# A change to a kernel

A Trainium2 kernel in Tile for eight cores. Each change is traced through the code before it is run; then its result is given, and at the end why.

## The inputs

From the reference program:

~~~python
D_MODEL = 1024
BATCH = 1
SEQ = 512
DEPTH = 1
HEAD_DIM = 64
NSA_HEADS = 8
NSA_KV_GROUPS = 2
NSA_REP = NSA_HEADS // NSA_KV_GROUPS
SB_HEADS = 8
CMP_BLOCK = 32
CMP_STRIDE = 16
CMP_HIDDEN = 2 * HEAD_DIM
SEL_BLOCK = 64
SEL_TOPK = 8
WINDOW = 512
Q_BLOCK = 128
SEL_Q_CHUNK = 64
D_FF = -(-8 * D_MODEL // (3 * 256)) * 256
RMS_EPS = 1e-6
NEG_INF = -1e30
FORCE_PRIORITY = 1e4
ATTN_SCALE = 1.0 / math.sqrt(HEAD_DIM)
NSA_Q_DIM = NSA_HEADS * HEAD_DIM
NSA_KV_DIM = 6 * NSA_KV_GROUPS * HEAD_DIM
NSA_GATE_DIM = 3 * NSA_HEADS
SB_QKV_DIM = 3 * SB_HEADS * HEAD_DIM
MERGE_DIM = 2 * D_MODEL
D_IN = NSA_Q_DIM + NSA_KV_DIM + NSA_GATE_DIM + SB_QKV_DIM + MERGE_DIM
IN_SPLITS = (NSA_Q_DIM, NSA_Q_DIM + NSA_KV_DIM, NSA_Q_DIM + NSA_KV_DIM + NSA_GATE_DIM,
             NSA_Q_DIM + NSA_KV_DIM + NSA_GATE_DIM + SB_QKV_DIM)
kernel_name = "hybrid_nsa_stickbreaking_gated_block"
_drawn_inputs = setup_float32
def setup_float32(seed: int = 0) -> dict:
    key = jax.random.key(0)
    ks = jax.random.split(key, 20)
    def dense(k, shape, fan_in):
        return jax.random.normal(k, shape, jnp.float32) * (fan_in ** -0.5)
    def gain(k, shape):
        return 1.0 + 0.05 * jax.random.normal(k, shape, jnp.float32)
    L = DEPTH
    cmp_in = CMP_BLOCK * HEAD_DIM
    return {
        "x": jax.random.normal(ks[0], (BATCH, SEQ, D_MODEL), jnp.float32),
        "c": jax.random.normal(ks[1], (BATCH, D_MODEL), jnp.float32),
        "w_ada": dense(ks[2], (L, D_MODEL, 6 * D_MODEL), D_MODEL),
        "b_ada": 0.02 * jax.random.normal(ks[3], (L, 6 * D_MODEL), jnp.float32),
        "norm_mix_g": gain(ks[4], (L, D_MODEL)),
        "w_in": dense(ks[5], (L, D_MODEL, D_IN), D_MODEL),
        "cmp_pos_k": 0.02 * jax.random.normal(ks[6], (L, CMP_BLOCK, HEAD_DIM), jnp.float32),
        "cmp_w1_k": dense(ks[7], (L, cmp_in, CMP_HIDDEN), cmp_in),
        "cmp_w2_k": dense(ks[8], (L, CMP_HIDDEN, HEAD_DIM), CMP_HIDDEN),
        "cmp_pos_v": 0.02 * jax.random.normal(ks[9], (L, CMP_BLOCK, HEAD_DIM), jnp.float32),
        "cmp_w1_v": dense(ks[10], (L, cmp_in, CMP_HIDDEN), cmp_in),
        "cmp_w2_v": dense(ks[11], (L, CMP_HIDDEN, HEAD_DIM), CMP_HIDDEN),
        "w_proj_a": dense(ks[12], (L, NSA_Q_DIM, D_MODEL), NSA_Q_DIM),
        "w_proj_b": dense(ks[13], (L, SB_HEADS * HEAD_DIM, D_MODEL), SB_HEADS * HEAD_DIM),
        "w_out": dense(ks[14], (L, D_MODEL, D_MODEL), D_MODEL),
        "norm_ffn_g": gain(ks[15], (L, D_MODEL)),
        "w_ffn_gate": dense(ks[16], (L, D_MODEL, D_FF), D_MODEL),
        "w_ffn_up": dense(ks[17], (L, D_MODEL, D_FF), D_MODEL),
        "w_ffn_down": dense(ks[18], (L, D_FF, D_MODEL), D_FF),
        "norm_final_g": gain(ks[19], (D_MODEL,)),
    }
def setup_float32(seed=0):
    import zlib
    import numpy as np
    out = dict(_drawn_inputs(seed))
    spreads = {}
    factors = {'cmp_pos_k': 174.793, 'cmp_pos_v': 28.519}
    for name, (base, spread) in spreads.items():
        noise = np.random.default_rng([zlib.crc32(name.encode()), seed]).standard_normal(out[name].shape)
        drawn = base * np.exp(spread * noise) if base else spread * noise
        out[name] = __import__('jax').numpy.asarray(drawn.astype(out[name].dtype))
    for name, factor in factors.items():
        out[name] = (out[name] * factor).astype(out[name].dtype)
    return out
def setup_inputs():
    return {k: jnp.asarray(v).astype(jnp.bfloat16) for k, v in setup_float32(0).items()}
~~~

## The kernel

This version passes the check below.

~~~python
import numpy as np
import ml_dtypes
import concourse.bass as bass
from concourse import mybir
BF = mybir.dt.bfloat16
F32 = mybir.dt.float32
ACT = mybir.ActivationFunctionType
ALU = mybir.AluOpType
AX = mybir.AxisListType
GROUPS = [list(range(8))]
NEG = -1e30
CORES = ("core_a", "core_b", "hbm")
def input_shard_spec():
    return {
        "c": (None, CORES),
        "w_ada": (None, CORES, None),
        "w_ffn_gate": (None, None, CORES),
        "w_ffn_up": (None, None, CORES),
        "w_ffn_down": (None, CORES, None),
    }
def _tables():
    p = np.arange(128)[:, None]
    f = np.arange(128)[None, :]
    causal = np.where(f <= p, 0.0, NEG).astype(np.float32)
    strict = np.where(p < f, 0.0, NEG).astype(np.float32)
    ntri = -(p > f).astype(np.float32)
    t = p[:, :, None] + 128 * np.arange(4)[None, :, None]
    end = 16 * np.arange(31)[None, None, :] + 31
    cmask = np.where(t >= end, 0.0, NEG).reshape(128, 124).astype(np.float32)
    rowok = (t[:, :, 0] >= 31).astype(np.float32)
    const = np.concatenate([causal, strict, ntri, cmask, rowok], 1)
    slope = 2.0 ** -(np.arange(8) + 1.0)
    rows = np.concatenate([np.arange(512) - 256.0, 16 * np.arange(31) + 31 - 256.0, [0.0]])
    alibi = slope[:, None] * rows[None, :]
    return const.astype(ml_dtypes.bfloat16), alibi.astype(ml_dtypes.bfloat16)
def kernel(tc, ins, outs):
    nc = tc.nc
    const_np, alibi_np = _tables()
    const_d = nc.inline_tensor(const_np, name="const_tab")
    alibi_d = nc.inline_tensor(alibi_np, name="alibi_tab")
    with tc.sbuf_pool(name="sb", bufs=1) as sb, tc.sbuf_pool(name="wk", bufs=3) as wk, tc.psum_pool(
        name="ps", bufs=8
    ) as pp, tc.manual_schedule(engines={mybir.EngineType.PE, mybir.EngineType.Activation}):
        _body(tc, ins, outs, const_d, alibi_d, sb, wk, pp)
def _body(tc, ins, outs, const_d, alibi_d, sb, wk, pp):
    nc = tc.nc
    V, S, T, G = nc.vector, nc.scalar, nc.tensor, nc.gpsimd
    ld = nc.sync.dma_start
    def ps(shape, dt=F32):
        return pp.tile(shape, dt, name="ps", tag="ps")
    def T_(shape, dt, name, tag=None):
        return sb.tile(shape, dt, name=name, tag=tag or name)
    ccol = T_([128, 1], BF, "ccol")
    ld(out=ccol[:], in_=ins["c"][0].unsqueeze(1))
    wa = T_([128, 6144], BF, "wa")
    ld(out=wa[:, 0:2048], in_=ins["w_ada"][0, :, 0:2048])
    x_sb = T_([128, 4, 1024], BF, "x_sb")
    for i in range(4):
        ld(out=x_sb[:, i, :], in_=ins["x"][0, i * 128:(i + 1) * 128, :])
    rows = T_([72, 128], BF, "rows")
    S.dma_start(out=rows[0:48, :], in_=ins["b_ada"][0].rearrange("(k p) -> k p", p=128))
    S.dma_start(out=rows[48:56, :], in_=ins["norm_mix_g"][0].rearrange("(k p) -> k p", p=128))
    pid = nc.sync.partition_id()
    grp = pid // 4
    W_in = ins["w_in"][0].rearrange("(k p) n -> p k n", p=128)
    wT = T_([128, 8, 704], BF, "wT")
    wV = T_([128, 8, 195], BF, "wV")
    def kv(i):
        return 512 + i * 128 + grp * 64
    def win(dst, off, n):
        ld(out=dst, in_=W_in[:, :, bass.ds(off, n)])
    SBO = 1304
    win(wT[:, :, 0:64], pid * 64, 64)
    win(wT[:, :, 64:128], pid * 64 + SBO, 64)
    win(wT[:, :, 128:192], kv(0), 64)
    win(wT[:, :, 192:256], pid * 64 + SBO + 512, 64)
    const = T_([128, 512], BF, "const")
    S.dma_start(out=const[:], in_=const_d[:, :])
    win(wV[:, :, 128:192], pid * 64 + SBO + 1024, 64)
    win(wV[:, :, 0:64], kv(3), 64)
    win(wV[:, :, 64:128], kv(5), 64)
    win(wV[:, :, 192:195], pid * 3 + 1280, 3)
    win(wT[:, :, 256:320], kv(2), 64)
    win(wT[:, :, 320:384], kv(4), 64)
    ksel = T_([65, 512], BF, "ksel")
    kwin = T_([65, 512], BF, "kwin")
    kc = T_([65, 32], BF, "kc")
    ld(out=ksel[64:65, :], in_=alibi_d[bass.ds(pid, 1), 0:512])
    ld(out=kwin[64:65, :], in_=alibi_d[bass.ds(pid, 1), 0:512])
    ld(out=kc[64:65, :], in_=alibi_d[bass.ds(pid, 1), 512:544])
    win(wT[:, :, 384:448], kv(1), 64)
    ld(out=rows[56:64, :], in_=ins["norm_ffn_g"][0].rearrange("(k p) -> k p", p=128))
    ld(out=rows[64:72, :], in_=ins["norm_final_g"].rearrange("(k p) -> k p", p=128))
    w1 = T_([128, 2, 16, 128], BF, "w1")
    w2 = T_([128, 2, 64], BF, "w2")
    posr = T_([32, 128], BF, "posr")
    for j, n in enumerate(("k", "v")):
        ld(out=posr[16 * j:16 * j + 16, :], in_=ins["cmp_pos_" + n][0].rearrange("(k l) d -> k (l d)", l=2))
        ld(out=w1[:, j], in_=ins["cmp_w1_" + n][0].rearrange("(k p) n -> p k n", p=128))
        ld(out=w2[:, j], in_=ins["cmp_w2_" + n][0])
    win(wT[:, :, 448:704], pid * 256 + 2840, 256)
    xo = T_([64, 1024], BF, "xo")
    ld(out=xo[:], in_=ins["x"][0, bass.ds(pid * 64, 64), :])
    wp = T_([128, 8, 1024], BF, "wp")
    for hh in range(2):
        for r0, nm in ((0, "w_proj_a"), (64, "w_proj_b")):
            ld(
                out=wp[r0:r0 + 64, 4 * hh:4 * hh + 4],
                in_=ins[nm][0, 256 * hh:256 * hh + 256].rearrange("(h p) n -> p h n", p=64),
            )
    ld(out=wa[:, 2048:6144], in_=ins["w_ada"][0, :, 2048:6144])
    wo = T_([128, 8, 1024], BF, "wo")
    for kk in range(4):
        ld(out=wo[:, 2 * kk:2 * kk + 2], in_=ins["w_out"][0, 256 * kk:256 * kk + 256].rearrange("(k p) n -> p k n", p=128))
    wg = T_([128, 8, 352], BF, "wg")
    wu = T_([128, 8, 352], BF, "wu")
    wd = T_([128, 3, 1024], BF, "wd")
    for hh in range(2):
        for w, nm in ((wg, "w_ffn_gate"), (wu, "w_ffn_up")):
            ld(out=w[:, 4 * hh:4 * hh + 4], in_=ins[nm][0, 512 * hh:512 * hh + 512].rearrange("(k p) n -> p k n", p=128))
    ld(out=wd[:, 0:2], in_=ins["w_ffn_down"][0, 0:256].rearrange("(k p) n -> p k n", p=128))
    ld(out=wd[0:96, 2], in_=ins["w_ffn_down"][0, 256:352])
    causal = const[:, 0:128]
    strict = const[:, 128:256]
    ntri = const[:, 256:384]
    cmask = const[:, 384:508]
    rowok = const[:, 508:512]
    onesb = T_([128, 128], BF, "onesb")
    G.memset(onesb[:], 1.0)
    ident_t = T_([128, 128], BF, "ident")
    G.affine_select(
        ident_t[:], onesb[:], pattern=[[1, 128]], compare_op=ALU.is_equal, fill=0.0, base=0, channel_multiplier=-1
    )
    ident = ident_t[:]
    nones = T_([128, 128], BF, "nones")
    G.memset(nones[:], -1.0)
    zer = T_([128, 64], BF, "zer")
    G.memset(zer[:], 0.0)
    eps = T_([128, 1], F32, "eps")
    V.memset(eps[:], 1e-6)
    half = T_([128, 4], F32, "half")
    V.memset(half[:], -0.5)
    qa = T_([65, 512], BF, "qa")
    V.memset(qa[64:65, :], 1.0)
    cth = T_([128, 1], F32, "cth")
    S.activation(cth[:], ccol[:], ACT.Tanh, scale=0.5)
    csi = T_([128, 1], F32, "csi")
    V.scalar_tensor_tensor(csi[:], cth[:], 1.0, ccol[:], op0=ALU.add, op1=ALU.mult)
    csb = T_([128, 1], BF, "csb")
    V.tensor_scalar_mul(csb[:], csi[:], 0.5)
    def mod_partial(t0, n, name):
        mp = ps([128, n])
        for j in range(n):
            T.matmul(mp[:, j:j + 1], lhsT=wa[:, (t0 + j) * 128:(t0 + j + 1) * 128], rhs=csb[:], start=True, stop=True)
        m = T_([128, n], F32, name + "m")
        V.tensor_copy(m[:], mp[:])
        M = T_([128, 8, n], F32, name + "g")
        with tc.collective(replica_groups=GROUPS, shared_outs=[M[:]], sems=1) as cc:
            inc = cc.remote_dma_broadcast_einops(M[:], m[:], remote_sem=cc.sems[0], repeat="R p f -> S p R f")
            cc.wait_inc(cc.sems[0], inc, acquire=[M[:]])
        return M
    def mod_sum(M, t0, n, name):
        o = T_([128, n], F32, name)
        V.tensor_reduce(o[:], M[:].rearrange("p r f -> p f r"), axis=AX.X, op=ALU.add)
        V.tensor_tensor(o[:], o[:], bcol[:, t0:t0 + n], op=ALU.add)
        return o
    M1g = mod_partial(0, 16, "M1")
    cps = ps([128, 56], BF)
    T.transpose(cps[:], rows[0:56, :], ident[0:56, 0:56])
    bcol = T_([128, 56], F32, "bcol")
    V.tensor_copy(bcol[:], cps[:])
    ms = T_([128, 4], F32, "ms")
    rstd = T_([128, 4], F32, "rstd")
    xn = T_([128, 4, 1024], BF, "xn")
    pts = [ps([128, 2, 512], BF) for _ in range(4)]
    for i in range(4):
        junk = wk.tile([128, 1024], BF, name="junk", bufs=2)
        S.activation(junk[:], x_sb[:, i, :], ACT.Square, accum_out=ms[:, i:i + 1])
        V.tensor_scalar(ms[:, i:i + 1], ms[:, i:i + 1], 1.0 / 1024, 1e-6, op0=ALU.mult, op1=ALU.add)
        G.tensor_tensor(rstd[:, i:i + 1], ms[:, i:i + 1], half[:, 0:1], op=ALU.pow)
        V.tensor_scalar_mul(xn[:, i, :], x_sb[:, i, :], rstd[:, i:i + 1])
        for k in range(8):
            T.transpose(pts[k // 2][:, k % 2, i * 128:(i + 1) * 128], xn[:, i, k * 128:(k + 1) * 128], ident)
    M1 = mod_sum(M1g, 0, 16, "M1")
    gs1 = T_([128, 8], F32, "gs1")
    V.scalar_tensor_tensor(gs1[:], M1[:, 8:16], 1.0, bcol[:, 48:56], op0=ALU.add, op1=ALU.mult)
    hT = T_([128, 8, 512], BF, "hT")
    for kk in range(4):
        k = 2 * kk
        pt = pts[kk]
        V.tensor_scalar(hT[:, k, :], pt[:, 0, :], gs1[:, k:k + 1], M1[:, k:k + 1], op0=ALU.mult, op1=ALU.add)
        S.activation(hT[:, k + 1, :], pt[:, 1, :], ACT.Identity, scale=gs1[:, k + 1:k + 2], bias=M1[:, k + 1:k + 2])
    def projT(c0, n=128):
        o = ps([128, 512])
        for k in range(8):
            T.matmul(o[0:n, :], lhsT=wT[:, k, c0:c0 + n], rhs=hT[:, k, :], start=(k == 0), stop=(k == 7))
        return o
    sbq = T_([128, 512], BF, "sbq")
    sbk = T_([128, 512], BF, "sbk")
    KV2 = [T_([128, 8, 34], BF, f"KV2{j}") for j in range(2)]
    o = projT(0)
    V.tensor_scalar_mul(qa[0:64, :], o[0:64, :], 0.125)
    S.activation(sbq[64:128, :], o[64:128, :], ACT.Copy, scale=0.125)
    def cmp_in(j, o):
        v = o[0:64, :].rearrange("p (m l two) -> p l m two", l=8, two=2)
        V.tensor_copy(KV2[j][0:64, :, 0:32], v[:, :, :, 0])
        V.tensor_copy(KV2[j][64:128, :, 0:32], v[:, :, :, 1])
    o = projT(128)
    S.copy(sbk[64:128, :], o[64:128, :])
    cmp_in(0, o)
    sp = T_([128, 4, 512], BF, "sp")
    ls = T_([128, 4, 512], BF, "ls")
    aT = T_([128, 4, 512], BF, "aT")
    for j in (3, 2, 1, 0):
        q0 = 128 * j
        z = ps([128, 512])
        T.matmul(z[:, q0:], lhsT=sbk[64:128, q0:q0 + 128], rhs=sbq[64:128, q0:], start=True, stop=False)
        T.matmul(z[:, q0:q0 + 128], lhsT=ident, rhs=strict, start=False, stop=True)
        S.activation(sp[:, j, q0:], z[:, q0:], ACT.Softplus)
        V.tensor_tensor(ls[:, j, q0:], z[:, q0:], sp[:, j, q0:], op=ALU.subtract)
    vtok = T_([128, 4, 192], BF, "vtok")
    gat = T_([128, 4, 3], F32, "gat")
    vps = []
    for ii in range(2):
        o = ps([128, 2, 195])
        for i2 in range(2):
            i = 2 * ii + i2
            for k in range(8):
                T.matmul(
                    o[:, i2, :], lhsT=hT[:, k, i * 128:(i + 1) * 128], rhs=wV[:, k, :], start=(k == 0), stop=(k == 7)
                )
        V.tensor_copy(vtok[:, 2 * ii:2 * ii + 2, :], o[:, :, 0:192])
        vps.append(o)
    o = projT(256)
    V.tensor_copy(ksel[0:64, :], o[0:64, :])
    S.copy(kwin[0:64, :], o[64:128, :])
    for ii in range(2):
        S.activation(gat[:, 2 * ii:2 * ii + 2, :], vps[ii][:, :, 192:195], ACT.Tanh, scale=0.5)
    V.tensor_scalar(gat[:], gat[:], 0.5, 0.5, op0=ALU.mult, op1=ALU.add)
    V.tensor_tensor(gat[:, :, 0], gat[:, :, 0], rowok, op=ALU.mult)
    po = ps([128, 512])
    T.matmul(po[0:64, :], lhsT=zer[:], rhs=hT[:, 0, :], start=True, stop=False, skip_group_check=True)
    def sb_L(j):
        q0 = 128 * j
        L = ps([128, 512])
        T.matmul(L[:, q0:], lhsT=ident, rhs=ls[:, j, q0:], start=True, stop=False)
        T.matmul(L[:, q0:], lhsT=ntri, rhs=sp[:, j, q0:], start=False, stop=(j == 3))
        for jj in range(j + 1, 4):
            T.matmul(L[:, 128 * jj:], lhsT=nones[:], rhs=sp[:, jj, 128 * jj:], start=False, stop=(jj == 3))
        S.activation(aT[:, j, q0:], L[:, q0:], ACT.Exp)
    def sb_pv(j):
        T.matmul(
            po[64:128, 128 * j:], lhsT=vtok[:, j, 128:192], rhs=aT[:, j, 128 * j:],
            start=(j == 0), stop=(j == 3), skip_group_check=True,
        )
    tiles = [(b, i) for i in (3, 2, 1, 0) for b in range(2)]
    nmx = T_([128, 2, 4], F32, "nmx")
    den = T_([128, 2, 4], F32, "den")
    rec = T_([128, 2, 4], F32, "rec")
    pbuf, xbuf = {}, {}
    def att_s(t):
        b, i = tiles[t]
        n = 128 * (i + 1)
        s = ps([128, 512])
        T.matmul(s[:, 0:n], lhsT=qa[:, i * 128:(i + 1) * 128], rhs=(ksel, kwin)[b][:, 0:n], start=True, stop=False)
        T.matmul(s[:, n - 128:n], lhsT=ident, rhs=causal, start=False, stop=True)
        V.tensor_reduce(nmx[:, b, i:i + 1], s[:, 0:n], axis=AX.X, op=ALU.max, negate=True)
        p = wk.tile([128, 512], BF, name="p")
        S.activation(p[:, 0:n], s[:, 0:n], ACT.Exp, bias=nmx[:, b, i:i + 1], accum_out=den[:, b, i:i + 1])
        V.reciprocal(rec[:, b, i:i + 1], den[:, b, i:i + 1])
        V.tensor_scalar(
            p[:, 0:n], p[:, 0:n], rec[:, b, i:i + 1], gat[:, i, 1 + b:2 + b], op0=ALU.mult, op1=ALU.mult
        )
        pbuf[t] = p
    def att_x(t):
        b, i = tiles[t]
        pt = ps([128, 512], BF)
        for j in range(i + 1):
            T.transpose(pt[:, j * 128:(j + 1) * 128], pbuf[t][:, j * 128:(j + 1) * 128], ident)
        x = wk.tile([128, 512], BF, name="pT")
        V.tensor_copy(x[:, 0:128 * (i + 1)], pt[:, 0:128 * (i + 1)])
        xbuf[t] = x
    def att_p(t):
        b, i = tiles[t]
        for j in range(i + 1):
            T.matmul(
                po[0:64, i * 128:(i + 1) * 128], lhsT=vtok[:, j, 64 * b:64 * b + 64],
                rhs=xbuf[t][:, j * 128:(j + 1) * 128], start=False, stop=False, skip_group_check=True,
            )
    sb_L(3)
    sb_L(2)
    o = projT(384, 64)
    cmp_in(1, o)
    sb_L(1)
    att_s(0)
    sb_L(0)
    att_s(1)
    pc = ps([128, 32], BF)
    T.transpose(pc[:], posr[:], ident[0:32, 0:32])
    for j in range(2):
        V.tensor_copy(KV2[j][:, :, 32:34], pc[:, 16 * j:16 * j + 16].rearrange("p (h l) -> p l h", h=2))
    att_s(2)
    hid = ps([128, 2, 33])
    for j in range(2):
        for l in range(16):
            hi = l // 8
            T.matmul(
                hid[:, j, :], lhsT=w1[:, j, l, :], rhs=KV2[j][:, l % 8, hi:hi + 33], start=(l == 0), stop=(l == 15)
            )
    hx = T_([128, 2, 31], F32, "hx")
    pb = T_([128, 2], F32, "pb")
    V.tensor_copy(pb[:], hid[:, :, 32])
    for j in range(2):
        V.tensor_scalar_add(hx[:, j, :], hid[:, j, 0:31], pb[:, j:j + 1])
    hu = T_([128, 2, 31], F32, "hu")
    G.tensor_tensor(hu[:], hx[:], hx[:], op=ALU.mult)
    G.tensor_scalar(hu[:], hu[:], 0.044715, 1.0, op0=ALU.mult, op1=ALU.add)
    G.tensor_tensor(hu[:], hu[:], hx[:], op=ALU.mult)
    att_x(0)
    att_s(3)
    S.activation(hu[:], hu[:], ACT.Tanh, scale=0.7978845608028654)
    V.scalar_tensor_tensor(hu[:], hu[:], 1.0, hx[:], op0=ALU.add, op1=ALU.mult)
    hg = T_([128, 2, 31], BF, "hg")
    V.tensor_scalar_mul(hg[:], hu[:], 0.5)
    mth = T_([128, 2, 512], BF, "mth")
    o = projT(448)
    S.activation(mth[:, 0, :], o[:], ACT.Tanh, scale=0.5)
    att_x(1)
    att_p(0)
    att_s(4)
    kcp = ps([128, 31])
    T.matmul(kcp[0:64, :], lhsT=w2[:, 0, :], rhs=hg[:, 0, :], start=True, stop=True)
    V.tensor_copy(kc[0:64, 0:31], kcp[0:64, :])
    vcp = ps([128, 64])
    T.matmul(vcp[0:31, :], lhsT=hg[:, 1, :], rhs=w2[:, 1, :], start=True, stop=True)
    vc = T_([31, 64], BF, "vc")
    V.tensor_copy(vc[:], vcp[0:31, :])
    att_x(2)
    att_p(1)
    att_s(5)
    sc = ps([128, 4, 31])
    T.matmul(
        sc[:].rearrange("p a b -> p (a b)"), lhsT=ident, rhs=cmask, start=True, stop=False, skip_group_check=True
    )
    for i in range(4):
        T.matmul(
            sc[:, i, :], lhsT=qa[:, i * 128:(i + 1) * 128], rhs=kc[:, 0:31], start=False, stop=(i == 3),
            skip_group_check=True,
        )
    cmx = T_([128, 4], F32, "cmx")
    V.tensor_reduce(cmx[:], sc[:], axis=AX.X, op=ALU.max)
    cs = T_([128, 4, 31], F32, "cs")
    V.tensor_tensor(cs[:], sc[:], cmx[:].unsqueeze(2).to_broadcast([128, 4, 31]), op=ALU.subtract)
    S.activation(cs[:], cs[:], ACT.Exp)
    cden = T_([128, 4], F32, "cden")
    V.tensor_reduce(cden[:], cs[:], axis=AX.X, op=ALU.add)
    V.reciprocal(cden[:], cden[:])
    V.tensor_tensor(cden[:], cden[:], gat[:, :, 0], op=ALU.mult)
    cp = T_([128, 4, 31], BF, "cp")
    V.tensor_tensor(cp[:], cs[:], cden[:].unsqueeze(2).to_broadcast([128, 4, 31]), op=ALU.mult)
    att_x(3)
    att_p(2)
    att_s(6)
    for j in range(4):
        sb_pv(j)
    o = projT(576)
    S.activation(mth[:, 1, :], o[:], ACT.Tanh, scale=0.5)
    att_x(4)
    att_p(3)
    att_s(7)
    cpt = ps([32, 512], BF)
    for i in range(4):
        T.transpose(cpt[0:31, i * 128:(i + 1) * 128], cp[:, i, :], ident)
    cpT = T_([31, 512], BF, "cpT")
    V.tensor_copy(cpT[:], cpt[0:31, :])
    att_x(5)
    att_p(4)
    att_x(6)
    T.matmul(po[0:64, :], lhsT=vc[:], rhs=cpT[:], start=False, stop=False, skip_group_check=True)
    att_p(5)
    att_x(7)
    att_p(6)
    att_p(7)
    oT = T_([128, 512], BF, "oT")
    V.tensor_copy(oT[:, 0:256], po[:, 0:256])
    S.copy(oT[:, 256:512], po[:, 256:512])
    OT = T_([128, 8, 64], BF, "OT")
    with tc.collective(replica_groups=GROUPS, shared_outs=[OT[:]], sems=1) as cc:
        inc = cc.remote_dma_broadcast_einops(OT[:], oT[:], remote_sem=cc.sems[0], rearrange="R p (S t) -> S p R t")
        cc.wait_inc(cc.sems[0], inc, acquire=[OT[:]])
    MT = T_([128, 8, 2, 64], BF, "MT")
    with tc.collective(replica_groups=GROUPS, shared_outs=[MT[:]], sems=1) as cc:
        inc = cc.remote_dma_broadcast_einops(MT[:], mth[:], remote_sem=cc.sems[0], rearrange="R p m (S t) -> S p R m t")
        cc.wait_inc(cc.sems[0], inc, acquire=[MT[:]])
    MTv = MT[:].rearrange("p r m t -> p (r m) t")
    M2g = mod_partial(16, 32, "M2")
    gfull = ps([128, 72], BF)
    T.transpose(gfull[:], rows[:, :], ident[0:72, 0:72])
    gcol = T_([128, 16], F32, "gcol")
    V.tensor_copy(gcol[:], gfull[:, 56:72])
    M2 = mod_sum(M2g, 16, 32, "M2")
    g1h = T_([128, 8], F32, "g1h")
    V.tensor_scalar_mul(g1h[:], M2[:, 0:8], 0.5)
    gs2 = T_([128, 8], F32, "gs2")
    V.scalar_tensor_tensor(gs2[:], M2[:, 16:24], 1.0, gcol[:, 0:8], op0=ALU.add, op1=ALU.mult)
    xop = ps([128, 8, 64], BF)
    for k in range(8):
        T.transpose(xop[:, k, :], xo[:, k * 128:(k + 1) * 128], ident[0:64, 0:64])
    xoT = T_([128, 8, 64], F32, "xoT")
    S.copy(xoT[:], xop[:])
    dum = T_([128, 1], F32, "dum")
    S.activation(dum[:], eps[:], ACT.Sqrt)
    yT = T_([128, 8, 64], BF, "yT")
    for hf in range(2):
        ya = ps([128, 4, 64])
        yb = ps([128, 4, 64])
        for c4 in range(4):
            c = 4 * hf + c4
            for h in range(8):
                for r0, y in ((0, ya), (64, yb)):
                    T.matmul(
                        y[:, c4, :], lhsT=wp[r0:r0 + 64, h, c * 128:(c + 1) * 128], rhs=OT[r0:r0 + 64, h, :],
                        start=(h == 0), stop=(h == 7),
                    )
        y0 = wk.tile([128, 4, 64], F32, name="y0", bufs=2)
        y1 = wk.tile([128, 4, 64], F32, name="y1", bufs=2)
        V.scalar_tensor_tensor(y0[:], MTv[:, 4 * hf:4 * hf + 4, :], 1.0, ya[:], op0=ALU.add, op1=ALU.mult)
        V.scalar_tensor_tensor(y1[:], MTv[:, 8 + 4 * hf:12 + 4 * hf, :], 1.0, yb[:], op0=ALU.add, op1=ALU.mult)
        V.tensor_tensor(yT[:, 4 * hf:4 * hf + 4], y0[:], y1[:], op=ALU.add)
    px = [ps([128, 4, 64]) for _ in range(2)]
    for kh in range(2):
        for ch in range(2):
            for k in range(4 * kh, 4 * kh + 4):
                for c4 in range(4):
                    c = 4 * ch + c4
                    T.matmul(
                        px[ch][:, c4, :], lhsT=wo[:, k, c * 128:(c + 1) * 128], rhs=yT[:, k, :],
                        start=(k == 0 and c4 == 0), stop=(k == 7), skip_group_check=True,
                    )
    x1 = T_([128, 8, 64], F32, "x1")
    u = T_([128, 8, 64], F32, "u")
    sq = T_([128, 8, 64], BF, "sq")
    pm = ps([128, 64])
    for ch in range(2):
        for c4 in range(4):
            c = 4 * ch + c4
            V.scalar_tensor_tensor(
                x1[:, c, :], px[ch][:, c4, :], g1h[:, c:c + 1], xoT[:, c, :], op0=ALU.mult, op1=ALU.add
            )
        hs = slice(4 * ch, 4 * ch + 4)
        S.activation(sq[:, hs], x1[:, hs], ACT.Square)
        for c in range(4 * ch, 4 * ch + 4):
            T.matmul(pm[:], lhsT=onesb[:], rhs=sq[:, c, :], start=(c == 0), stop=(c == 7))
            G.tensor_scalar_mul(u[:, c, :], x1[:, c, :], gs2[:, c:c + 1])
    rs = T_([128, 64], F32, "rs")
    S.activation(rs[:], pm[:], ACT.Sqrt, scale=1.0 / 1024, bias=eps[:])
    S.activation(dum[:], eps[:], ACT.Silu)
    rs2 = T_([128, 64], F32, "rs2")
    V.reciprocal(rs2[:], rs[:])
    h2 = [T_([128, 2, 64], BF, f"h2{q}") for q in range(4)]
    H = [T_([128, 8, 2, 64], BF, f"H{q}") for q in range(4)]
    for q in range(4):
        cs_ = slice(2 * q, 2 * q + 2)
        V.tensor_tensor(u[:, cs_], u[:, cs_], rs2[:].unsqueeze(1).to_broadcast([128, 2, 64]), op=ALU.mult)
        V.tensor_tensor(
            h2[q][:], u[:, cs_], M2[:, 8 + 2 * q:10 + 2 * q].unsqueeze(2).to_broadcast([128, 2, 64]), op=ALU.add
        )
    with tc.collective(replica_groups=GROUPS, shared_outs=[t[:] for t in H], sems=4) as cc:
        incs = [
            cc.remote_dma_broadcast_einops(H[q][:], h2[q][:], remote_sem=cc.sems[q], repeat="R p k t -> S p R k t")
            for q in range(4)
        ]
        for q in range(4):
            cc.wait_inc(cc.sems[q], incs[q], acquire=[H[q][:]])
    act = T_([128, 3, 512], BF, "act")
    gu = [[ps([128, 512]) for _ in range(2)] for _ in range(3)]
    for q in range(4):
        for f in range(3):
            n = 128 if f < 2 else 96
            for wi, w in enumerate((wg, wu)):
                for k2 in range(2):
                    k = 2 * q + k2
                    T.matmul(
                        gu[f][wi][0:n, :], lhsT=w[:, k, f * 128:f * 128 + n], rhs=H[q][:, :, k2, :],
                        start=(k == 0), stop=(k == 7),
                    )
    for f in range(3):
        n = 128 if f < 2 else 96
        sg = wk.tile([128, 512], F32, name="sg", bufs=2)
        S.activation(sg[0:n, :], gu[f][0][0:n, :], ACT.Silu)
        V.tensor_tensor(act[0:n, f, :], sg[0:n, :], gu[f][1][0:n, :], op=ALU.mult)
    fo = [T_([128, 2, 512], BF, f"fo{q}") for q in range(4)]
    F = [T_([128, 8, 2, 64], BF, f"F{q}") for q in range(4)]
    with tc.collective(replica_groups=GROUPS, shared_outs=[t[:] for t in F], sems=4) as cc:
        for q in range(4):
            oo = [ps([128, 512]) for _ in range(2)]
            for f in range(3):
                n = 128 if f < 2 else 96
                for c2 in range(2):
                    c = 2 * q + c2
                    T.matmul(
                        oo[c2][:], lhsT=wd[0:n, f, c * 128:(c + 1) * 128], rhs=act[0:n, f, :],
                        start=(f == 0), stop=(f == 2),
                    )
            V.tensor_copy(fo[q][:, 0, :], oo[0][:])
            S.copy(fo[q][:, 1, :], oo[1][:])
            inc = cc.remote_dma_broadcast_einops(
                F[q][:], fo[q][:], remote_sem=cc.sems[q], rearrange="R p c (S t) -> S p R c t"
            )
        for q in range(4):
            cc.wait_inc(cc.sems[q], inc, acquire=[F[q][:]])
    x2 = T_([128, 8, 64], F32, "x2")
    sq2 = T_([128, 8, 64], BF, "sq2")
    xg = T_([128, 8, 64], BF, "xg")
    pf = ps([64, 1])
    po2 = ps([64, 1024], BF)
    for q in range(4):
        sm = ps([128, 2, 64])
        for R in range(8):
            T.matmul(sm[:], lhsT=ident, rhs=F[q][:, R, :, :], start=(R == 0), stop=(R == 7))
        for c2 in range(2):
            c = 2 * q + c2
            V.scalar_tensor_tensor(
                x2[:, c, :], sm[:, c2, :], M2[:, 24 + c:25 + c], x1[:, c, :], op0=ALU.mult, op1=ALU.add
            )
        cs_ = slice(2 * q, 2 * q + 2)
        S.activation(sq2[:, cs_], x2[:, cs_], ACT.Square)
        V.tensor_tensor(
            xg[:, cs_], x2[:, cs_], gcol[:, 8 + 2 * q:10 + 2 * q].unsqueeze(2).to_broadcast([128, 2, 64]), op=ALU.mult
        )
        for c in range(2 * q, 2 * q + 2):
            T.matmul(pf[:], lhsT=sq2[:, c, :], rhs=onesb[:, 0:1], start=(c == 0), stop=(c == 7))
            T.transpose(po2[:, c * 128:(c + 1) * 128], xg[:, c, :], ident)
    fr = T_([64, 1], F32, "fr")
    V.tensor_scalar(fr[:], pf[:], 1.0 / 1024, 1e-6, op0=ALU.mult, op1=ALU.add)
    fr2 = T_([64, 1], F32, "fr2")
    G.tensor_tensor(fr2[:], fr[:], half[0:64, 0:1], op=ALU.pow)
    os_ = [T_([64, 512], BF, f"os{q}") for q in range(2)]
    O = [T_([64, 8, 512], BF, f"O{q}", tag=("wp", "wo")[q]) for q in range(2)]
    V.tensor_scalar_mul(os_[0][:], po2[:, 0:512], fr2[:])
    S.activation(os_[1][:], po2[:, 512:1024], ACT.Copy, scale=fr2[:])
    with tc.collective(replica_groups=GROUPS, shared_outs=[t[:] for t in O], sems=2) as cc:
        for q in range(2):
            inc = cc.remote_dma_broadcast_einops(O[q][:], os_[q][:], remote_sem=cc.sems[q], repeat="R p f -> S p R f")
        for q in range(2):
            cc.wait_inc(cc.sems[q], inc, acquire=[O[q][:]])
    ov = outs[0][0].rearrange("(r t) d -> t r d", t=64)
    for q in range(2):
        ld(out=ov[:, :, 512 * q:512 * q + 512], in_=O[q][:])
~~~

## The check

Each version is built for the chip and then run in the instruction-level simulator with its race detector on. The run must end, and the outputs must be finite and agree with the reference within bounds. A version can fail by a data race, a semaphore race, a deadlock, NaN or inf, wrong values, a read of memory that it has not written, or a refusal by the build. The simulator fills memory that was never written with NaN and refuses most reads of bytes that still belong to an earlier tile. Tile gives a tile its slot at its first write; tiles of one tag take their slots in the order in which the code first writes them, while other ready work may be reordered; a deadlock over slots is found when the kernel is built.

## Change 1, to the kernel above

~~~diff
--- before.py
+++ after.py
@@ -154,17 +154,19 @@
             T.matmul(mp[:, j:j + 1], lhsT=wa[:, (t0 + j) * 128:(t0 + j + 1) * 128], rhs=csb[:], start=True, stop=True)
         m = T_([128, n], F32, name + "m")
         V.tensor_copy(m[:], mp[:])
-        M = T_([128, 8, n], F32, name + "g")
-        with tc.collective(replica_groups=GROUPS, shared_outs=[M[:]], sems=1) as cc:
-            inc = cc.remote_dma_broadcast_einops(M[:], m[:], remote_sem=cc.sems[0], repeat="R p f -> S p R f")
-            cc.wait_inc(cc.sems[0], inc, acquire=[M[:]])
-        return M
+        return m
+    def share(cc, q, M, m):
+        inc = cc.remote_dma_broadcast_einops(M[:], m[:], remote_sem=cc.sems[q], repeat="R p f -> S p R f")
+        cc.wait_inc(cc.sems[q], inc, acquire=[M[:]])
     def mod_sum(M, t0, n, name):
         o = T_([128, n], F32, name)
         V.tensor_reduce(o[:], M[:].rearrange("p r f -> p f r"), axis=AX.X, op=ALU.add)
         V.tensor_tensor(o[:], o[:], bcol[:, t0:t0 + n], op=ALU.add)
         return o
-    M1g = mod_partial(0, 16, "M1")
+    M1g = T_([128, 8, 16], F32, "M1g")
+    m1 = mod_partial(0, 16, "M1")
+    with tc.collective(replica_groups=GROUPS, shared_outs=[M1g[:]], sems=1) as cc:
+        share(cc, 0, M1g, m1)
     cps = ps([128, 56], BF)
     T.transpose(cps[:], rows[0:56, :], ident[0:56, 0:56])
     bcol = T_([128, 56], F32, "bcol")
@@ -175,9 +177,14 @@
     pts = [ps([128, 2, 512], BF) for _ in range(4)]
     for i in range(4):
         junk = wk.tile([128, 1024], BF, name="junk", bufs=2)
-        S.activation(junk[:], x_sb[:, i, :], ACT.Square, accum_out=ms[:, i:i + 1])
-        V.tensor_scalar(ms[:, i:i + 1], ms[:, i:i + 1], 1.0 / 1024, 1e-6, op0=ALU.mult, op1=ALU.add)
-        G.tensor_tensor(rstd[:, i:i + 1], ms[:, i:i + 1], half[:, 0:1], op=ALU.pow)
+        if i % 2 == 0:
+            S.activation(junk[:], x_sb[:, i, :], ACT.Square, scale=1.0 / 32, accum_out=ms[:, i:i + 1])
+        else:
+            V.scalar_tensor_tensor(
+                junk[:], x_sb[:, i, :], 1.0 / 1024, x_sb[:, i, :], op0=ALU.mult, op1=ALU.mult,
+                accum_out=ms[:, i:i + 1],
+            )
+        G.tensor_scalar(rstd[:, i:i + 1], ms[:, i:i + 1], 1e-6, -0.5, op0=ALU.add, op1=ALU.pow)
         V.tensor_scalar_mul(xn[:, i, :], x_sb[:, i, :], rstd[:, i:i + 1])
         for k in range(8):
             T.transpose(pts[k // 2][:, k % 2, i * 128:(i + 1) * 128], xn[:, i, k * 128:(k + 1) * 128], ident)
@@ -198,16 +205,18 @@
     sbq = T_([128, 512], BF, "sbq")
     sbk = T_([128, 512], BF, "sbk")
     KV2 = [T_([128, 8, 34], BF, f"KV2{j}") for j in range(2)]
-    o = projT(0)
+    o, o2 = ps([128, 512]), ps([128, 512])
+    for k in range(8):
+        T.matmul(o[:], lhsT=wT[:, k, 0:128], rhs=hT[:, k, :], start=(k == 0), stop=(k == 7))
+        T.matmul(o2[:], lhsT=wT[:, k, 128:256], rhs=hT[:, k, :], start=(k == 0), stop=(k == 7))
     V.tensor_scalar_mul(qa[0:64, :], o[0:64, :], 0.125)
     S.activation(sbq[64:128, :], o[64:128, :], ACT.Copy, scale=0.125)
     def cmp_in(j, o):
         v = o[0:64, :].rearrange("p (m l two) -> p l m two", l=8, two=2)
         V.tensor_copy(KV2[j][0:64, :, 0:32], v[:, :, :, 0])
         V.tensor_copy(KV2[j][64:128, :, 0:32], v[:, :, :, 1])
-    o = projT(128)
-    S.copy(sbk[64:128, :], o[64:128, :])
-    cmp_in(0, o)
+    S.copy(sbk[64:128, :], o2[64:128, :])
+    cmp_in(0, o2)
     sp = T_([128, 4, 512], BF, "sp")
     ls = T_([128, 4, 512], BF, "ls")
     aT = T_([128, 4, 512], BF, "aT")
@@ -287,127 +296,127 @@
                 po[0:64, i * 128:(i + 1) * 128], lhsT=vtok[:, j, 64 * b:64 * b + 64],
                 rhs=xbuf[t][:, j * 128:(j + 1) * 128], start=False, stop=False, skip_group_check=True,
             )
-    sb_L(3)
-    sb_L(2)
-    o = projT(384, 64)
-    cmp_in(1, o)
-    sb_L(1)
-    att_s(0)
-    sb_L(0)
-    att_s(1)
-    pc = ps([128, 32], BF)
-    T.transpose(pc[:], posr[:], ident[0:32, 0:32])
-    for j in range(2):
-        V.tensor_copy(KV2[j][:, :, 32:34], pc[:, 16 * j:16 * j + 16].rearrange("p (h l) -> p l h", h=2))
-    att_s(2)
-    hid = ps([128, 2, 33])
-    for j in range(2):
-        for l in range(16):
-            hi = l // 8
+    OT = T_([128, 8, 64], BF, "OT")
+    MT = T_([128, 8, 2, 64], BF, "MT")
+    M2g = T_([128, 8, 32], F32, "M2g")
+    gcol = T_([128, 16], F32, "gcol")
+    xoT = T_([128, 8, 64], F32, "xoT")
+    with tc.collective(replica_groups=GROUPS, shared_outs=[M2g[:], MT[:], OT[:]], sems=3) as cc:
+        sb_L(3)
+        sb_L(2)
+        o = projT(384, 64)
+        cmp_in(1, o)
+        sb_L(1)
+        att_s(0)
+        sb_L(0)
+        att_s(1)
+        pc = ps([128, 32], BF)
+        T.transpose(pc[:], posr[:], ident[0:32, 0:32])
+        for j in range(2):
+            V.tensor_copy(KV2[j][:, :, 32:34], pc[:, 16 * j:16 * j + 16].rearrange("p (h l) -> p l h", h=2))
+        att_s(2)
+        hid = ps([128, 2, 33])
+        for j in range(2):
+            for l in range(16):
+                hi = l // 8
+                T.matmul(
+                    hid[:, j, :], lhsT=w1[:, j, l, :], rhs=KV2[j][:, l % 8, hi:hi + 33], start=(l == 0), stop=(l == 15)
+                )
+        hx = T_([128, 2, 31], F32, "hx")
+        pb = T_([128, 2], F32, "pb")
+        V.tensor_copy(pb[:], hid[:, :, 32])
+        for j in range(2):
+            V.tensor_scalar_add(hx[:, j, :], hid[:, j, 0:31], pb[:, j:j + 1])
+        hu = T_([128, 2, 31], F32, "hu")
+        G.tensor_tensor(hu[:], hx[:], hx[:], op=ALU.mult)
+        G.tensor_scalar(hu[:], hu[:], 0.044715, 1.0, op0=ALU.mult, op1=ALU.add)
+        G.tensor_tensor(hu[:], hu[:], hx[:], op=ALU.mult)
+        att_x(0)
+        att_s(3)
+        S.activation(hu[:], hu[:], ACT.Tanh, scale=0.7978845608028654)
+        V.scalar_tensor_tensor(hu[:], hu[:], 1.0, hx[:], op0=ALU.add, op1=ALU.mult)
+        hg = T_([128, 2, 31], BF, "hg")
+        V.tensor_scalar_mul(hg[:], hu[:], 0.5)
+        mth = T_([128, 2, 512], BF, "mth")
+        o = projT(448)
+        S.activation(mth[:, 0, :], o[:], ACT.Tanh, scale=0.5)
+        att_x(1)
+        att_p(0)
+        att_s(4)
+        kcp = ps([128, 31])
+        T.matmul(kcp[0:64, :], lhsT=w2[:, 0, :], rhs=hg[:, 0, :], start=True, stop=True)
+        V.tensor_copy(kc[0:64, 0:31], kcp[0:64, :])
+        vcp = ps([128, 64])
+        T.matmul(vcp[0:31, :], lhsT=hg[:, 1, :], rhs=w2[:, 1, :], start=True, stop=True)
+        vc = T_([31, 64], BF, "vc")
+        V.tensor_copy(vc[:], vcp[0:31, :])
+        att_x(2)
+        att_p(1)
+        att_s(5)
+        sc = ps([128, 4, 31])
+        T.matmul(
+            sc[:].rearrange("p a b -> p (a b)"), lhsT=ident, rhs=cmask, start=True, stop=False, skip_group_check=True
+        )
+        for i in range(4):
             T.matmul(
-                hid[:, j, :], lhsT=w1[:, j, l, :], rhs=KV2[j][:, l % 8, hi:hi + 33], start=(l == 0), stop=(l == 15)
-            )
-    hx = T_([128, 2, 31], F32, "hx")
-    pb = T_([128, 2], F32, "pb")
-    V.tensor_copy(pb[:], hid[:, :, 32])
-    for j in range(2):
-        V.tensor_scalar_add(hx[:, j, :], hid[:, j, 0:31], pb[:, j:j + 1])
-    hu = T_([128, 2, 31], F32, "hu")
-    G.tensor_tensor(hu[:], hx[:], hx[:], op=ALU.mult)
-    G.tensor_scalar(hu[:], hu[:], 0.044715, 1.0, op0=ALU.mult, op1=ALU.add)
-    G.tensor_tensor(hu[:], hu[:], hx[:], op=ALU.mult)
-    att_x(0)
-    att_s(3)
-    S.activation(hu[:], hu[:], ACT.Tanh, scale=0.7978845608028654)
-    V.scalar_tensor_tensor(hu[:], hu[:], 1.0, hx[:], op0=ALU.add, op1=ALU.mult)
-    hg = T_([128, 2, 31], BF, "hg")
-    V.tensor_scalar_mul(hg[:], hu[:], 0.5)
-    mth = T_([128, 2, 512], BF, "mth")
-    o = projT(448)
-    S.activation(mth[:, 0, :], o[:], ACT.Tanh, scale=0.5)
-    att_x(1)
-    att_p(0)
-    att_s(4)
-    kcp = ps([128, 31])
-    T.matmul(kcp[0:64, :], lhsT=w2[:, 0, :], rhs=hg[:, 0, :], start=True, stop=True)
-    V.tensor_copy(kc[0:64, 0:31], kcp[0:64, :])
-    vcp = ps([128, 64])
-    T.matmul(vcp[0:31, :], lhsT=hg[:, 1, :], rhs=w2[:, 1, :], start=True, stop=True)
-    vc = T_([31, 64], BF, "vc")
-    V.tensor_copy(vc[:], vcp[0:31, :])
-    att_x(2)
-    att_p(1)
-    att_s(5)
-    sc = ps([128, 4, 31])
-    T.matmul(
-        sc[:].rearrange("p a b -> p (a b)"), lhsT=ident, rhs=cmask, start=True, stop=False, skip_group_check=True
-    )
-    for i in range(4):
-        T.matmul(
-            sc[:, i, :], lhsT=qa[:, i * 128:(i + 1) * 128], rhs=kc[:, 0:31], start=False, stop=(i == 3),
-            skip_group_check=True,
-        )
-    cmx = T_([128, 4], F32, "cmx")
-    V.tensor_reduce(cmx[:], sc[:], axis=AX.X, op=ALU.max)
-    cs = T_([128, 4, 31], F32, "cs")
-    V.tensor_tensor(cs[:], sc[:], cmx[:].unsqueeze(2).to_broadcast([128, 4, 31]), op=ALU.subtract)
-    S.activation(cs[:], cs[:], ACT.Exp)
-    cden = T_([128, 4], F32, "cden")
-    V.tensor_reduce(cden[:], cs[:], axis=AX.X, op=ALU.add)
-    V.reciprocal(cden[:], cden[:])
-    V.tensor_tensor(cden[:], cden[:], gat[:, :, 0], op=ALU.mult)
-    cp = T_([128, 4, 31], BF, "cp")
-    V.tensor_tensor(cp[:], cs[:], cden[:].unsqueeze(2).to_broadcast([128, 4, 31]), op=ALU.mult)
-    att_x(3)
-    att_p(2)
-    att_s(6)
-    for j in range(4):
-        sb_pv(j)
-    o = projT(576)
-    S.activation(mth[:, 1, :], o[:], ACT.Tanh, scale=0.5)
-    att_x(4)
-    att_p(3)
-    att_s(7)
-    cpt = ps([32, 512], BF)
-    for i in range(4):
-        T.transpose(cpt[0:31, i * 128:(i + 1) * 128], cp[:, i, :], ident)
-    cpT = T_([31, 512], BF, "cpT")
-    V.tensor_copy(cpT[:], cpt[0:31, :])
-    att_x(5)
-    att_p(4)
-    att_x(6)
-    T.matmul(po[0:64, :], lhsT=vc[:], rhs=cpT[:], start=False, stop=False, skip_group_check=True)
-    att_p(5)
-    att_x(7)
-    att_p(6)
-    att_p(7)
-    oT = T_([128, 512], BF, "oT")
-    V.tensor_copy(oT[:, 0:256], po[:, 0:256])
-    S.copy(oT[:, 256:512], po[:, 256:512])
-    OT = T_([128, 8, 64], BF, "OT")
-    with tc.collective(replica_groups=GROUPS, shared_outs=[OT[:]], sems=1) as cc:
-        inc = cc.remote_dma_broadcast_einops(OT[:], oT[:], remote_sem=cc.sems[0], rearrange="R p (S t) -> S p R t")
-        cc.wait_inc(cc.sems[0], inc, acquire=[OT[:]])
-    MT = T_([128, 8, 2, 64], BF, "MT")
-    with tc.collective(replica_groups=GROUPS, shared_outs=[MT[:]], sems=1) as cc:
-        inc = cc.remote_dma_broadcast_einops(MT[:], mth[:], remote_sem=cc.sems[0], rearrange="R p m (S t) -> S p R m t")
-        cc.wait_inc(cc.sems[0], inc, acquire=[MT[:]])
+                sc[:, i, :], lhsT=qa[:, i * 128:(i + 1) * 128], rhs=kc[:, 0:31], start=False, stop=(i == 3),
+                skip_group_check=True,
+            )
+        cmx = T_([128, 4], F32, "cmx")
+        V.tensor_reduce(cmx[:], sc[:], axis=AX.X, op=ALU.max)
+        cs = T_([128, 4, 31], F32, "cs")
+        V.tensor_tensor(cs[:], sc[:], cmx[:].unsqueeze(2).to_broadcast([128, 4, 31]), op=ALU.subtract)
+        S.activation(cs[:], cs[:], ACT.Exp)
+        cden = T_([128, 4], F32, "cden")
+        V.tensor_reduce(cden[:], cs[:], axis=AX.X, op=ALU.add)
+        V.reciprocal(cden[:], cden[:])
+        V.tensor_tensor(cden[:], cden[:], gat[:, :, 0], op=ALU.mult)
+        cp = T_([128, 4, 31], BF, "cp")
+        V.tensor_tensor(cp[:], cs[:], cden[:].unsqueeze(2).to_broadcast([128, 4, 31]), op=ALU.mult)
+        share(cc, 0, M2g, mod_partial(16, 32, "M2"))
+        att_x(3)
+        att_p(2)
+        att_s(6)
+        for j in range(4):
+            sb_pv(j)
+        o = projT(576)
+        S.activation(mth[:, 1, :], o[:], ACT.Tanh, scale=0.5)
+        inc = cc.remote_dma_broadcast_einops(MT[:], mth[:], remote_sem=cc.sems[1], rearrange="R p m (S t) -> S p R m t")
+        cc.wait_inc(cc.sems[1], inc, acquire=[MT[:]])
+        att_x(4)
+        att_p(3)
+        att_s(7)
+        cpt = ps([32, 512], BF)
+        for i in range(4):
+            T.transpose(cpt[0:31, i * 128:(i + 1) * 128], cp[:, i, :], ident)
+        cpT = T_([31, 512], BF, "cpT")
+        V.tensor_copy(cpT[:], cpt[0:31, :])
+        att_x(5)
+        gfull = ps([128, 72], BF)
+        T.transpose(gfull[:], rows[:, :], ident[0:72, 0:72])
+        V.tensor_copy(gcol[:], gfull[:, 56:72])
+        xop = ps([128, 8, 64], BF)
+        for k in range(8):
+            T.transpose(xop[:, k, :], xo[:, k * 128:(k + 1) * 128], ident[0:64, 0:64])
+        S.copy(xoT[:], xop[:])
+        att_p(4)
+        att_x(6)
+        T.matmul(po[0:64, :], lhsT=vc[:], rhs=cpT[:], start=False, stop=False, skip_group_check=True)
+        att_p(5)
+        att_x(7)
+        att_p(6)
+        att_p(7)
+        oT = T_([128, 512], BF, "oT")
+        V.tensor_copy(oT[:, 0:256], po[:, 0:256])
+        S.copy(oT[:, 256:512], po[:, 256:512])
+        inc = cc.remote_dma_broadcast_einops(OT[:], oT[:], remote_sem=cc.sems[2], rearrange="R p (S t) -> S p R t")
+        cc.wait_inc(cc.sems[2], inc, acquire=[OT[:]])
     MTv = MT[:].rearrange("p r m t -> p (r m) t")
-    M2g = mod_partial(16, 32, "M2")
-    gfull = ps([128, 72], BF)
-    T.transpose(gfull[:], rows[:, :], ident[0:72, 0:72])
-    gcol = T_([128, 16], F32, "gcol")
-    V.tensor_copy(gcol[:], gfull[:, 56:72])
     M2 = mod_sum(M2g, 16, 32, "M2")
     g1h = T_([128, 8], F32, "g1h")
     V.tensor_scalar_mul(g1h[:], M2[:, 0:8], 0.5)
     gs2 = T_([128, 8], F32, "gs2")
     V.scalar_tensor_tensor(gs2[:], M2[:, 16:24], 1.0, gcol[:, 0:8], op0=ALU.add, op1=ALU.mult)
-    xop = ps([128, 8, 64], BF)
-    for k in range(8):
-        T.transpose(xop[:, k, :], xo[:, k * 128:(k + 1) * 128], ident[0:64, 0:64])
-    xoT = T_([128, 8, 64], F32, "xoT")
-    S.copy(xoT[:], xop[:])
     dum = T_([128, 1], F32, "dum")
     S.activation(dum[:], eps[:], ACT.Sqrt)
     yT = T_([128, 8, 64], BF, "yT")
@@ -438,7 +447,6 @@
                         start=(k == 0 and c4 == 0), stop=(k == 7), skip_group_check=True,
                     )
     x1 = T_([128, 8, 64], F32, "x1")
-    u = T_([128, 8, 64], F32, "u")
     sq = T_([128, 8, 64], BF, "sq")
     pm = ps([128, 64])
     for ch in range(2):
@@ -451,20 +459,25 @@
         S.activation(sq[:, hs], x1[:, hs], ACT.Square)
         for c in range(4 * ch, 4 * ch + 4):
             T.matmul(pm[:], lhsT=onesb[:], rhs=sq[:, c, :], start=(c == 0), stop=(c == 7))
-            G.tensor_scalar_mul(u[:, c, :], x1[:, c, :], gs2[:, c:c + 1])
     rs = T_([128, 64], F32, "rs")
     S.activation(rs[:], pm[:], ACT.Sqrt, scale=1.0 / 1024, bias=eps[:])
     S.activation(dum[:], eps[:], ACT.Silu)
     rs2 = T_([128, 64], F32, "rs2")
     V.reciprocal(rs2[:], rs[:])
+    warm = ps([128, 512])
+    for _ in range(8):
+        T.matmul(warm[:], lhsT=onesb[:], rhs=hT[:, 0, :], start=True, stop=True)
     h2 = [T_([128, 2, 64], BF, f"h2{q}") for q in range(4)]
     H = [T_([128, 8, 2, 64], BF, f"H{q}") for q in range(4)]
+    u = T_([128, 8, 64], F32, "u")
     for q in range(4):
         cs_ = slice(2 * q, 2 * q + 2)
-        V.tensor_tensor(u[:, cs_], u[:, cs_], rs2[:].unsqueeze(1).to_broadcast([128, 2, 64]), op=ALU.mult)
-        V.tensor_tensor(
-            h2[q][:], u[:, cs_], M2[:, 8 + 2 * q:10 + 2 * q].unsqueeze(2).to_broadcast([128, 2, 64]), op=ALU.add
-        )
+        V.tensor_tensor(u[:, cs_], x1[:, cs_], rs2[:].unsqueeze(1).to_broadcast([128, 2, 64]), op=ALU.mult)
+        for c2 in range(2):
+            c = 2 * q + c2
+            V.tensor_scalar(
+                h2[q][:, c2, :], u[:, c, :], gs2[:, c:c + 1], M2[:, 8 + c:9 + c], op0=ALU.mult, op1=ALU.add
+            )
     with tc.collective(replica_groups=GROUPS, shared_outs=[t[:] for t in H], sems=4) as cc:
         incs = [
             cc.remote_dma_broadcast_einops(H[q][:], h2[q][:], remote_sem=cc.sems[q], repeat="R p k t -> S p R k t")
@@ -513,32 +526,43 @@
     sq2 = T_([128, 8, 64], BF, "sq2")
     xg = T_([128, 8, 64], BF, "xg")
     pf = ps([64, 1])
-    po2 = ps([64, 1024], BF)
-    for q in range(4):
+    po2 = [ps([64, 512], BF) for _ in range(2)]
+    sms = []
+    def tail_sum(q):
         sm = ps([128, 2, 64])
         for R in range(8):
             T.matmul(sm[:], lhsT=ident, rhs=F[q][:, R, :, :], start=(R == 0), stop=(R == 7))
+        sms.append(sm)
+    def tail_x2(q):
         for c2 in range(2):
             c = 2 * q + c2
             V.scalar_tensor_tensor(
-                x2[:, c, :], sm[:, c2, :], M2[:, 24 + c:25 + c], x1[:, c, :], op0=ALU.mult, op1=ALU.add
+                x2[:, c, :], sms[q][:, c2, :], M2[:, 24 + c:25 + c], x1[:, c, :], op0=ALU.mult, op1=ALU.add
             )
         cs_ = slice(2 * q, 2 * q + 2)
-        S.activation(sq2[:, cs_], x2[:, cs_], ACT.Square)
+        S.activation(sq2[:, cs_], x2[:, cs_], ACT.Square, scale=1.0 / 32)
         V.tensor_tensor(
             xg[:, cs_], x2[:, cs_], gcol[:, 8 + 2 * q:10 + 2 * q].unsqueeze(2).to_broadcast([128, 2, 64]), op=ALU.mult
         )
+    def tail_stat(q):
         for c in range(2 * q, 2 * q + 2):
             T.matmul(pf[:], lhsT=sq2[:, c, :], rhs=onesb[:, 0:1], start=(c == 0), stop=(c == 7))
-            T.transpose(po2[:, c * 128:(c + 1) * 128], xg[:, c, :], ident)
-    fr = T_([64, 1], F32, "fr")
-    V.tensor_scalar(fr[:], pf[:], 1.0 / 1024, 1e-6, op0=ALU.mult, op1=ALU.add)
+        for c in range(2 * q, 2 * q + 2):
+            T.transpose(po2[q // 2][:, (c % 4) * 128:(c % 4 + 1) * 128], xg[:, c, :], ident)
+    for q in range(4):
+        tail_sum(q)
+        if q:
+            tail_stat(q - 1)
+        tail_x2(q)
+    tail_stat(3)
+    frs = T_([64, 1], F32, "frs")
+    V.tensor_copy(frs[:], pf[:])
     fr2 = T_([64, 1], F32, "fr2")
-    G.tensor_tensor(fr2[:], fr[:], half[0:64, 0:1], op=ALU.pow)
+    G.tensor_scalar(fr2[:], frs[:], 1e-6, -0.5, op0=ALU.add, op1=ALU.pow)
     os_ = [T_([64, 512], BF, f"os{q}") for q in range(2)]
     O = [T_([64, 8, 512], BF, f"O{q}", tag=("wp", "wo")[q]) for q in range(2)]
-    V.tensor_scalar_mul(os_[0][:], po2[:, 0:512], fr2[:])
-    S.activation(os_[1][:], po2[:, 512:1024], ACT.Copy, scale=fr2[:])
+    V.tensor_scalar_mul(os_[0][:], po2[0][:], fr2[:])
+    S.activation(os_[1][:], po2[1][:], ACT.Copy, scale=fr2[:])
     with tc.collective(replica_groups=GROUPS, shared_outs=[t[:] for t in O], sems=2) as cc:
         for q in range(2):
             inc = cc.remote_dma_broadcast_einops(O[q][:], os_[q][:], remote_sem=cc.sems[q], repeat="R p f -> S p R f")
~~~

### Trace

1. Hunks in diff order, without judgement.
 - `mod_partial` now returns `m`. A new `share` does the broadcast and wait. `M1g` becomes a named tile with a one-semaphore collective.
 - RMS statistics: even `i` on ScalarE with `scale=1.0 / 32`, odd `i` on VectorE `scalar_tensor_tensor` with `accum_out`. `rstd` comes from `G.tensor_scalar` add/pow.
 - `projT(0)` and `projT(128)` become two interleaved groups in `o` and `o2`.
 - The attention section moves inside one collective over `M2g`, `MT`, `OT` with `sems=3`. The `M2` partial, `gfull` and `xop` move earlier.
 - `u` is now `x1*rs2`, with `gs2` and the shift applied per chunk. Eight `warm` matmuls are added.
 - Tail: `po2` becomes two tiles, `sms` is a list, the stages are software-pipelined, and `frs`/`fr2` are computed differently.

2. Names and bytes. `M1g` [128,8,16] F32 and `M2g` [128,8,32] F32 have the shapes and tags that `name + "g"` gave before. `M1m`, `M2m`, `M1`, `M2` remain distinct tags. `gcol` and `xoT` are only obtained earlier, and they are written by `V.tensor_copy(gcol[:], gfull[:, 56:72])` and `S.copy(xoT[:], xop[:])` before `gs2` and `x1` read them. `fr` is replaced by `frs`, both [64,1] F32. Every SBUF tag keeps its size, so no growth arises.

3. Statistics. Is the mean counted once? For i=0: Square of x/32 gives x²/1024, and `accum_out` sums it. For i=1: (x·1/1024)·x gives the same element. For i=3 the form is that of i=1. Then `(ms + 1e-6)^-0.5` is the former value. Operands: bf16 SBUF inputs, both starting at partition 0, so they share a quadrant; the accumulator column is F32. The reduction operator of `accum_out` on this VectorE form is not printed, and the Trainium skill does not say; a sum is the reading consistent with the code. The GpSimd op reads `ms` and writes `rstd`, both SBUF, with immediates, and `ALU.pow` already ran on GpSimd in this kernel.

4. `junk` has two slots: i=0 ScalarE, i=1 VectorE, i=2 reuses the slot of i=0 after that activation, i=3 the slot of i=1. Tile orders those write-after-write pairs. `ms` columns are disjoint, and each `rstd` column follows its own `ms` column as a tracked dependency.

5. `o`/`o2`. Two groups open at once: does one `start=True` clear the other's bits? The Trainium skill's PSUM page puts a clear at one 2 KiB bank by the quadrants written. Each tile is [128,512] F32 = 2048 bytes, one bank apiece, so k=0 clears two different banks, k=3 adds in both, and k=7 closes both. Readers: `qa`, `sbq` from `o`; `sbk` and `cmp_in(0, o2)` from `o2`. Columns 0:128 and 128:256 are the old ones.

6. The PSUM ring. Eight slots, PE and Activation in program order. A cycle needs a tile whose last reader comes later in code than the first write of a tile needing its slot. At the moved `M2` partial: `po` is held throughout; `s` of `att_s(5)`, `sc`, and `mp` are at most a few others, and their readers (`nmx`, `p`, `cmx`, `cs`, `M2m`) all stand beside them in code. After `att_x(5)`: `po`, `s` of `att_s(7)`, `cpt`, `pt`, `gfull`, `xop` make six, and only `po` waits on later PE work. `pbuf` and `xbuf` in `wk` keep their call order, so their three-slot rotation (t=0 transposed before `att_s(3)`, t=4 before `att_s(7)`) is as it was.

7. `po` accumulation. The new transposes write `gfull` and `xop`, separate tiles hence separate banks; two live tiles never share one. They cannot clear bits under `po`. `xop` is 8·64 bf16 = 1024 bytes, and `gfull` 144 bytes.

8. The collective. `sems=3`: sem 0 for `M2g`, 1 for `MT`, 2 for `OT`, each with one send and one wait on its own `inc`. Can increments mix? No index is shared, and the order is send 0, wait 0, send 1, wait 1, send 2, wait 2. Can cores wait in a ring? The `M2g` send depends on `csb`, `wa` and local PE progress; the `MT` send on `mth`, written at `projT(448)` and `projT(576)`; the `OT` send on `po`. None of these local values needs a peer's later message: `M2g`, `MT` and `OT` are first read after the block. Even if the waits sit on one in-order queue with the sends, every core runs the same sequence, and sem 0 is satisfiable before sem 1 is needed. The GpSimd `hu` operations precede all three waits. Which engine carries `wait_inc`, and when the ready signals go out, is not printed.

9. Does a peer's early write hit live data? `M2g`, `MT`, `OT` have their own tags with no earlier tenant, and `acquire=[...]` orders their local readers. The sources `M2m`, `mth`, `oT` are not rewritten after their sends.

10. FFN input. u = x1·rs2, then `gs2[:, c]` multiplies and `M2[:, 8+c]` adds. q=0 uses c=0,1; q=3 uses c=6,7, columns 14,15 of `M2`. That is the former formula, and both pointer scalars are F32. `u` is wholly written per q before `h2[q]`. `M2` and `gs2` come after the waits.

11. `warm`: `onesb` by `hT[:, 0, :]`, 512 columns, one bank, each complete in itself, both inputs written long before. No reader exists; its slot returns after its own matmuls. `pm` is closed at c=7 before it. Then `gu` needs six slots; `warm` and `pm` drain without `gu`.

12. Tail. First writes run sm0, sm1, pf, po2[0], sm2, sm3, po2[1]: seven tiles. The `oo` slots are freed by the `fo` copies, which precede. PE order: sum0, sum1, stat0, sum2, stat1, sum3, stat2, stat3. Does stat0 read `sq2` early? `tail_x2(0)` stands before it in code. Indices: q=1, c=2,3 gives `po2[0]` columns 256:512; q=2, c=4,5 gives `po2[1]` 0:256; q=3 its 256:512. `pf` runs start at c=0 to stop at c=7 in its own bank, while transposes go elsewhere. `sq2` carries x²/1024, so `(frs+1e-6)^-0.5` equals the former scale. The Trainium skill bars GpSimd from PSUM; `V.tensor_copy(frs[:], pf[:])` moves the value to SBUF first.

13. Weighing. No fault emerges. The riskiest access is the mid-block remote filling of `M2g` and `MT` while attention continues; separate `cc.sems[0..2]` with `acquire` close it, and no reader precedes the block's end. Remaining doubt: the `accum_out` form on VectorE and the builder's treatment of waits between sends. A pass is expected.

Verdict before the run: it passes the check (chance of passing: 82 in 100).

### Result

The version was refused by the build.

~~~text
AssertionError: tensor_scalar on nc.gpsimd: op0=add and op1=pow must each be one of bypass, add, subtract, mult, max, min, is_equal, is_gt, is_ge, is_le, is_lt, the Pool engine's TENSOR_SCALAR op set (neuron-cc: NCC_IXCG966 "Instruction engine check failed (Pool)"; a bit-vector op pair is a Vector-engine-only form there, NCC_IBIR766). not_equal and the bit-vector ops run on nc.vector.tensor_scalar; divide, pow, mod and abs_max on neither engine's tensor_scalar
~~~

## Trying a fix

The message refuses `tensor_scalar` on `nc.gpsimd` with `op0=add` and `op1=pow`: `pow` is outside the Pool engine's listed op set, and neither engine's `tensor_scalar` takes it. Change 1 wrote that pair twice: in `G.tensor_scalar(rstd[:, i:i + 1], ...)` for the first norm and in `G.tensor_scalar(fr2[:], ...)` for the final one. Before it, `pow` ran only through `G.tensor_tensor` with the exponent tile `half`, so step 3's precedent was a different instruction. Moving the pair to `nc.vector` would be refused too. The repair can supply the 1e-6 in a permitted `add`, then the power through `G.tensor_tensor`. `half` still holds -0.5. The scaling by 1/1024 stays inside the squares. At the tail the add replaces `V.tensor_copy(frs[:], pf[:])`, since GpSimd cannot read PSUM.

~~~diff
--- before.py
+++ after.py
@@ -185,5 +185,6 @@
                 accum_out=ms[:, i:i + 1],
             )
-        G.tensor_scalar(rstd[:, i:i + 1], ms[:, i:i + 1], 1e-6, -0.5, op0=ALU.add, op1=ALU.pow)
+        V.tensor_scalar_add(ms[:, i:i + 1], ms[:, i:i + 1], 1e-6)
+        G.tensor_tensor(rstd[:, i:i + 1], ms[:, i:i + 1], half[:, 0:1], op=ALU.pow)
         V.tensor_scalar_mul(xn[:, i, :], x_sb[:, i, :], rstd[:, i:i + 1])
         for k in range(8):
@@ -557,7 +558,7 @@
     tail_stat(3)
     frs = T_([64, 1], F32, "frs")
-    V.tensor_copy(frs[:], pf[:])
+    V.tensor_scalar_add(frs[:], pf[:], 1e-6)
     fr2 = T_([64, 1], F32, "fr2")
-    G.tensor_scalar(fr2[:], frs[:], 1e-6, -0.5, op0=ALU.add, op1=ALU.pow)
+    G.tensor_tensor(fr2[:], frs[:], half[0:64, 0:1], op=ALU.pow)
     os_ = [T_([64, 512], BF, f"os{q}") for q in range(2)]
     O = [T_([64, 8, 512], BF, f"O{q}", tag=("wp", "wo")[q]) for q in range(2)]
~~~

Both refused instructions are gone, and each replacement has a form that the passing kernel used: an add on VectorE and `pow` in a GpSimd `tensor_tensor` against `half`. The value stays (mean + 1e-6)^-0.5, and no tile or byte is added. The in-place add on `ms` is a tracked dependency. What remains is a second fault that the build had not reached: `accum_out` on the VectorE `scalar_tensor_tensor`, or the long collective with its PSUM slots. A pass is the likelier result. Chance of passing: 81 in 100.

The patched version passed the check.

The patched version passed in the simulator, without a run on a chip. The patch cures the fault for the check: both refused pairs are gone. The pass also settles the doubt about `accum_out` and the long collective. It gives up only the fused add and power, at the price of one more VectorE instruction per `i` in the first norm and none in the tail. Both places changed in one run, so neither is proven alone; no third place carries the pair.

## Why change 1 failed

An op counts as allowed for an instruction form on an engine, not for the engine as a whole; the refusal itself states this rule, as a set for Pool's `tensor_scalar`. Which of the two lines the build met is not said; likely the `rstd` line, which comes first in the code. Before the change, VectorE did the multiply and add, and the exponent came to GpSimd as the operand tile `half`. GpSimd's own `tensor_scalar`, on `hu`, used `mult` and `add`.

On a chip. The build refuses this version, so no program exists and nothing reaches a chip.

The trace in hindsight. Step 3 went wrong. It reached the faulty line, and closed it with "`ALU.pow` already ran on GpSimd in this kernel". That sentence is true of `G.tensor_tensor(rstd[:, i:i + 1], ms[:, i:i + 1], half[:, 0:1], op=ALU.pow)`, which is another instruction. The op set is not printed in the kernel, but a warning was: the passing code did add and multiply with `V.tensor_scalar` and kept a `half` tile filled with -0.5 solely as the exponent operand, twice, where an immediate would have been shorter.

Step 12 passed over the same pair at `fr2`, checking its value and that PSUM was avoided. Step 13 then ranked the remote fills as the riskiest access and named the `accum_out` form as a doubt, but never returned to the new op pair. The patched version keeps both the fills and that form, and passes.

Step 8 speaks of waits on an in-order queue. By default `cc.wait_inc` executes nothing, and this core's later accesses to the acquired buffer wait, so that doubt falls away.

To carry over. When a change moves an op to another instruction form or to another engine, check the op against the op set of that form on that engine: `pow` through GpSimd `tensor_tensor` says nothing about `pow` in `tensor_scalar`, which the build refuses.
